# A change to a kernel

A Trainium2 kernel in raw Bass. Each change is traced through the code before it is run; then its result is given, and at the end why.

## The inputs

From the reference program:

~~~python
D_MODEL = 1024
BATCH = 1
SEQ = 256
DEPTH = 2
N_MIXERS = 2
N_ATTN_LAYERS = (DEPTH + 1) // 2
N_CONV_LAYERS = DEPTH // 2
N_HEADS = 8
QK_NOPE_DIM = 128
QK_ROPE_DIM = 64
QK_HEAD_DIM = QK_NOPE_DIM + QK_ROPE_DIM
V_HEAD_DIM = 128
Q_LORA_RANK = 768
KV_LORA_RANK = 256
ROPE_THETA = 10000.0
Q_BLOCK = 128
CONV_WIDTH = 31
CONV_DIM = D_MODEL
N_EXPERTS = 16
N_GROUPS = 4
EXPERTS_PER_GROUP = N_EXPERTS // N_GROUPS
TOP_K = 2
EXPERT_FF = 512
NORM_EPS = 1e-6
kernel_name = 'hybrid_mla_conformer_grouped_moe'
~~~

The reference program's inputs, by name, type and shape:

~~~text
x: float32 [1, 256, 1024]
c: float32 [1, 1024]
positions: int32 [1, 256]
ada_w: float32 [2, 1024, 6144]
ada_b: float32 [2, 6144]
norm1_g: float32 [2, 1024]
norm2_g: float32 [2, 1024]
mla_w_dqkv: float32 [1, 1024, 1088]
mla_q_norm_g: float32 [1, 768]
mla_w_uq: float32 [1, 768, 1536]
mla_kv_norm_g: float32 [1, 256]
mla_w_ukv: float32 [1, 256, 2048]
mla_qk_q_g: float32 [1, 192]
mla_qk_k_g: float32 [1, 192]
mla_w_o: float32 [1, 1024, 1024]
conv_pw1_w: float32 [1, 1024, 2048]
conv_pw1_b: float32 [1, 2048]
conv_dw_w: float32 [1, 31, 1024]
conv_dw_b: float32 [1, 1024]
conv_ln_g: float32 [1, 1024]
conv_ln_b: float32 [1, 1024]
conv_pw2_w: float32 [1, 1024, 1024]
conv_pw2_b: float32 [1, 1024]
router_w: float32 [1024, 16]
router_bias: float32 [16]
moe_w_gate: float32 [2, 16, 1024, 512]
moe_w_up: float32 [2, 16, 1024, 512]
moe_w_down: float32 [2, 16, 512, 1024]
~~~

## The kernel

This version passes the check below. Parts that the changes do not touch are left out, as marked.

~~~python
from contextlib import ExitStack
import concourse.bass as bass
from concourse import mybir
P = 128
D = 1024
T = 256
KD = D // P
NT = T // P
HEADS = 8
PAIRS = HEADS // 2
NOPE = 128
ROPE = 64
QK = NOPE + ROPE
VD = 128
QR = 768
# ... lines 16 to 29 left out
RING = 3
SLOT_F = KD * 576
PIECE = 2048
# ... lines 33 to 40 stand in the diff
                  ("gq_nope", 1), ("gk_nope", 1), ("gq_rope", 1), ("gk_rope", 1), ("inv_freq", 1),
                  ("pw1_b", 2 * KD), ("dw_b", KD), ("ln_g", KD), ("ln_b", KD), ("pw2_b", KD), ("c", KD),
                  ("dw_w", KD * TAPS), ("router_w", KD * E)):
# ... lines 44 to 48 left out
for _name, _n in (("ident", P), ("ones", P), ("before", P), ("causal", 3 * P), ("rot", P), ("iota", SLOTS),
                  ("hsel", HEADS * HEADS), ("kpesel", HEADS), ("psel", PAIRS * HEADS),
# ... lines 51 to 59 left out
F32R = mybir.dt.float32r
TWO_PI = 6.283185307179586
PI_A = 6.28125
# ... lines 63 to 80 stand in the diff
    with ctx:
        def sb(name, shape, dt=F32):
            return ctx.enter_context(nc.sbuf_tensor(name, shape, dt))
        def sem(name):
            return ctx.enter_context(nc.semaphore(name))
        PS = ctx.enter_context(nc.psum_tensor("ps", [P, 8, 512], F32))
        ring = [sb(f"ring{s}", [P, SLOT_F]) for s in range(RING)]
        piece_hi = [sb(f"piece_hi{s}", [P, PIECE], F32R) for s in range(PBUF)]
        piece_lo = [sb(f"piece_lo{s}", [P, PIECE], F32R) for s in range(PBUF)]
        RX = sb("acts_split", [P, 2 * KD * T], F32R)
        XT = sb("XT", [P, KD, T])
        hT = sb("hT", [P, KD, T])
        V = sb("vecs", [P, NVEC])
        C = sb("consts", [P, NCON])
        rb = sb("router_bias", [P, E])
        mods = sb("mods", [P, 2, 48])
        gsc = sb("norm_gain", [P, 4, KD])
        sc = sb("silu_c", [P, KD])
        rstd = sb("rstd", [P, 512])
# ... lines 100 to 105 stand in the diff
            for s in shape:
                n *= s
            v = (WORK if of is None else of)[:, at:at + n]
            if len(shape) == 2:
                v = v.rearrange("p (a b) -> p a b", b=shape[1])
            if len(shape) == 3:
                v = v.rearrange("p (a b c) -> p a b c", b=shape[1], c=shape[2])
            return v
        xh, xl = view(0, KD, T, of=RX), view(KD * T, KD, T, of=RX)
        sq = view(0, KD, T)
        sq_rope = view(2048, PAIRS, T)
# ... lines 117 to 131 stand in the diff
        attn_sm = view(2304, 2, 8)
        hgT = view(0, KD, SLOTS + P)
        yT = view(5120, KD, SLOTS + P)
        small = view(5120, 2048)
        wperm = view(7168, NT, SLOTS)
        ysl = view(0, SB, D)
        wpT = view(10240, SB, T)
        sg = view(11264, FF)
        act = view(11776, FF)
        yb = view(12288, D)
        perm = view(0, NT, SLOTS, of=piece_hi[PBUF - 1])
        hch, hcl = view(0, KD, P, of=RX), view(KD * P, KD, P, of=RX)
        aTh, aTl = view(2048, KF, P, of=RX), view(2560, KF, P, of=RX)
        htokh, htokl = view(0, NT, D, of=RX), view(2048, NT, D, of=RX)
        upad = view(2048, KD, PADL + T)
# ... lines 147 to 160 stand in the diff
            return C[0:rows, CC[name] + at:CC[name] + at + n]
        ident, ones = con_("ident"), con_("ones")
        LT = range(2)
# ... lines 164 to 167 left out
        landed = [[sem(f"landed{ph}_{s}") for s in range(RING)] for ph in range(4)]
        hi_ready, lo_ready, piece_used = sems("hi_ready lo_ready piece_used", 4)
        raw_used, pool_used = sems("raw_used pool_used", 2)
        ada_summed, ada_pooled = sems("ada_summed ada_pooled")
        silu_c, ada_done, ada_stored, mods_ready = sems("silu_c ada_done ada_stored mods_ready")
        dve_seq, pool_seq, eps_ready = sems("dve_seq pool_seq eps_ready")
        resid = sem("residual_updated")
        norm_sq, norm_sum, norm_root, norm_scaled, h_ready, xh_ready, xl_ready = sems(
            "norm_sq norm_sum norm_root norm_scaled h_ready xh_ready xl_ready")
        angles, tables = sems("rope_angles rope_tables")
# ... lines 178 to 188 left out
        ln_sum, ln_mean, ln_centred, ln_sq, ln_var, ln_root, ln_scaled, ln_silu = sems(
# ... lines 190 to 227 left out
        def mixer_piece(mx, n):
            (kind, i), j = pieces[mx][n]
            raw = piece_raw(kind, i, j)
            if raw.shape[2] == ROPE:
                raw = raw.unsqueeze(2).to_broadcast([P, KD, 2, ROPE])
                hi, lo = (x.rearrange("p k (a n) -> p k a n", n=ROPE) for x in piece_bufs(n, KD, P))
            else:
                hi, lo = piece_bufs(n, raw.shape[1], raw.shape[2])
            return raw, hi, lo, (kind, i), j
        def moe_piece(j, i, end=False):
# ... lines 238 to 245 left out
            hi, lo = (x[b // 2][:, at:at + PIECE // 2].rearrange("p (k n) -> p k n", n=512)
                      for x in (piece_hi, piece_lo))
            return raw, hi, lo
        def upto(j, i, less=0):
# ... lines 250 to 260 left out
        def after(j, n=1):
# ... lines 262 to 267 left out
        def _(sp):
            def wait_consumed(mx, n):
                ph = 2 * mx
                us = units[mx]
                if us[n][0] == "ada" and us[n][1] in POOL_ADA:
                    sp.wait_ge(pool_used[mx], sum(u[0] == "ada" and u[1] in POOL_ADA for u in us[:n + 1]))
                else:
                    sp.wait_ge(raw_used[mx], sum(not (u[0] == "ada" and u[1] in POOL_ADA) for u in us[:n + 1]))
            def mixer_units(mx):
# ... lines 277 to 279 left out
                for n, (kind, i) in enumerate(units[mx]):
# ... lines 281 to 283 left out
                    elif mx:
                        sp.wait_ge(lo_ready[1], upto((inner, 3), 4 * s + 3) if s < 2 else upto((inner, 4), 3))
                    if kind == "pw1":
                        src = pw1.rearrange("(k p) (h n) -> h p k n", p=P, h=2)[:, :, :, 256 * i:256 * i + 256]
                        for half in range(2):
                            sp.dma_start(unit_ap(kind, i)[:, :, 256 * half:256 * half + 256],
                                         src[half]).then_inc(landed[ph][s], 16)
                    else:
                        sp.dma_start(unit_ap(kind, i), unit_source(kind, i)).then_inc(landed[ph][s], 16)
            def expert_unit(l, e, i, half):
                src = expert_w[i][l].rearrange("e (k p) n -> e p k n", p=P)
                src = src[bass.ds(e, 1)].rearrange("e p k n -> (e p) k n") if not isinstance(e, int) else src[e]
# ... lines 296 to 299 left out
                sp.dma_start(dst[part], src[part]).then_inc(landed[2 * l + 1][i], 16)
            def moe_units(l):
# ... lines 302 to 308 left out
                def step(j, final=False):
# ... lines 310 to 314 left out
                    for i in range(3):
# ... lines 316 to 319 left out
                        for half in range(2):
                            sp.wait_ge(lo_ready[2 * l + 1], upto(j, 4 * i + 2 * half + 1))
# ... lines 322 to 335 left out
        def wait_unit(eng, mx, u):
            n = at_of[u]
            per = [2 if v[0] == "pw1" else 1 for v in units[mx]]
            count = sum(per[m] for m in range(n + 1) if m % RING == n % RING)
            eng.wait_ge(landed[2 * mx][n % RING], 16 * count)
        @block.tensor
        def _(pe):
            mm = nc.tensor.matmul
            tr = nc.tensor.transpose
            def mm3(dst, lhs, rhs, start, stop):
# ... lines 346 to 363 stand in the diff
                    for k in (2 * i, 2 * i + 1):
                        ins = mm(PS[:, 4, 0:T], ones, sq[:, k, :], start=(k == 0), stop=(k == KD - 1))
                ins.then_inc(norm_sum, 1)
# ... lines 367 to 375 left out
            def lat():
                for n in range(5):
                    hi, lo = piece_bufs(n, KD, 256 if n < 4 else P)
# ... lines 379 to 383 left out
                    for m in range(2 if n < 4 else 1):
                        for k in range(KD):
                            if n == 0 and m == 0:
                                pe.wait_ge(xl_ready, k // 2 + 1)
# ... lines 388 to 404 left out
                mm(PS[:, 6, 0:T], con_("rot"), ropetmp[:, 1, :], start=True, stop=True).then_inc(kpe_rot, 1)
            def kv_piece(half):
                n = 5 + half
                _, hi, lo, _, _ = mixer_piece(0, n)
# ... lines 409 to 429 left out
            def q_piece(i):
                n = 7 + i
                _, hi, lo, _, _ = mixer_piece(0, n)
# ... lines 433 to 443 left out
            def k_stats():
# ... lines 445 to 448 left out
                mm(PS[0:HEADS, 5, 0:T], con_("kpesel", HEADS), kpe_sq, start=False, stop=True).then_inc(k_sum, 1)
# ... lines 450 to 458 left out
            def q_stats():
                pe.wait_ge(item_stored, 19)
                pe.wait_ge(bc_used, PAIRS)
# ... lines 462 to 476 left out
            def attn_scores(h):
# ... lines 478 to 484 left out
                for qb, at, n in ((0, 0, P), (1, P, 2 * P)):
                    q = slice(qb * P, (qb + 1) * P)
                    mm(b[:, at:at + n], qn[:, h, q], kn[:, h, 0:n], start=True, stop=False)
                    ins = mm(b[:, at:at + n], qr[r, g, q], kr[r, g, 0:n], start=False, stop=True)
                ins.then_inc(s_done, 1)
            def attn_values(h):
# ... lines 491 to 502 left out
                b = PS[:, 5 + h % 2, :]
                mm(b[:, 0:T], vt[:, 0, h * VD:(h + 1) * VD], pt[:, 0:T], start=True, stop=False)
                mm(b[:, P:T], vt[:, 1, h * VD:(h + 1) * VD], pt[:, T:T + P], start=False,
# ... lines 506 to 511 stand in the diff
                        for k in range(KD):
                            if i == 0 and m == 0:
                                free(k)
                            ins = mm3(PS[:, i, m * T:(m + 1) * T],
                                      (hi[:, k, m * P:(m + 1) * P], lo[:, k, m * P:(m + 1) * P]),
                                      (xh[:, k, :], xl[:, k, :]), k == 0, k == KD - 1)
# ... lines 518 to 520 left out
            def mixer0():
                pe.wait_ge(con_in, 16)
                pe.wait_ge(vec_in, 16)
                norm_sums(0)
                for a in range(4):
# ... lines 526 to 545 stand in the diff
                pe.wait_ge(glu_ready, c + 1)
                if c >= 2:
                    pe.wait_ge(conv_ready, c // 2 * 2)
                for j in range(PE_TAPS):
                    ins = mm(PS[:, 5 + c % 2, 0:T], diag[:, c % 2, j, :], upad[:, c, j:j + T], start=(j == 0),
                             stop=(j == PE_TAPS - 1))
                ins.then_inc(conv_pe, 1)
            def mixer1():
                norm_sums(2)
                for n in range(8):
                    i, half = divmod(n, 2)
                    _, hi, lo, _, _ = mixer_piece(1, n)
# ... lines 558 to 561 left out
                    for m in range(2):
                        for k in range(KD):
                            if n == 0 and m == 0:
                                pe.wait_ge(xl_ready, 4 + k // 2 + 1)
                            ins = mm3(PS[:, b, m * T:(m + 1) * T],
                                      (hi[:, k, m * P:(m + 1) * P], lo[:, k, m * P:(m + 1) * P]),
                                      (xh[:, k, :], xl[:, k, :]), k == 0, k == KD - 1)
                    ins.then_inc(glu_done, 1)
                    pe.wait_ge(glu_done, n + 1)
                    pe.sem_inc(piece_used[2], 1)
# ... lines 572 to 581 stand in the diff
                ins.then_inc(ln_sum, 1)
                for k in range(KD):
                    pe.wait_ge(ln_sq, k // 2 + 1)
                    ins = mm(PS[:, 5, 0:T], ones, sq[:, k, :], start=(k == 0), stop=(k == KD - 1))
                ins.then_inc(ln_var, 1)
# ... lines 587 to 593 stand in the diff
                            pe.wait_ge(h_ready, 8 * n + k + 1)
                        ins = mm(PS[:, 0, t * E:(t + 1) * E], hT[:, k, t * P:(t + 1) * P],
                                 vcol("router_w", k * E, E), start=(k == 0), stop=(k == KD - 1))
                ins.then_inc(logits_done, 1)
                for i in range(4):
                    t, half = divmod(i, 2)
                    if i >= 2:
                        pe.wait_ge(htokl_ready, 4 * l + i - 1)
                    for j in range(4):
                        ins = tr(PS[:, 5 + i % 2, j * P:(j + 1) * P],
                                 hT[:, half * 4 + j, t * P:(t + 1) * P], ident)
                    ins.then_inc(htok_done, 1)
                pe.wait_ge(picks_ready, l + 1)
                picks = [small[:, 256 + t * E:256 + (t + 1) * E] for t in range(NT)]
                b = PS[:, 1, :]
                mm(b[:, 0:E], con_("before"), picks[0], start=True, stop=True)
                mm(b[:, E:2 * E], con_("before"), picks[1], start=True, stop=False)
                mm(b[:, E:2 * E], ones, picks[0], start=False, stop=True)
                for t in range(NT):
                    ins = mm(b[0:E, 64:64 + P], picks[t], ones, start=(t == 0), stop=(t == NT - 1))
# ... lines 614 to 619 left out
                mm(b[0:E, 65:66], con_("tri16", E, 0, E), n16, start=True, stop=True).then_inc(offs_done, 1)
# ... lines 621 to 625 left out
                for k in range(KD):
                    if k == 0:
                        pe.wait_ge(perm_ready, 2 * l + NT)
# ... lines 629 to 636 left out
                pe.wait_ge(wperm_ready, 2 * l + NT)
# ... lines 638 to 654 left out
                def gate_up(j, first, second=False):
# ... lines 656 to 658 left out
                    for i in range(8):
# ... lines 660 to 664 left out
                        _, hi, lo = moe_piece(j, i)
                        pe.wait_ge(lo_ready[ph], upto(j, i))
# ... lines 667 to 676 left out
                def down(j, of, end=False):
                    for i in range(4):
                        half, q = divmod(i, 2)
                        p = i if end else i + 8
                        _, hi, lo = moe_piece(j, p, end)
                        pe.wait_ge(lo_ready[ph], upto(j, p))
# ... lines 683 to 723 left out
        def _(act_e):
            A = nc.scalar.activation
# ... lines 726 to 732 left out
            A(sc[:], vcol("c", 0, KD), ACT.Silu).then_inc(silu_c, 1)
            def norm(n):
                for i in range(4):
# ... lines 736 to 741 left out
                    A(sq[:, 2 * i:2 * i + 2, :], XT[:, 2 * i:2 * i + 2, :], ACT.Square).then_inc(norm_sq, 1)
                act_e.wait_ge(norm_sum, n + 1)
                A(root[:, 0:T], PS[:, 4, 0:T], ACT.Sqrt, bias=eps[:, 0:1], scale=1.0 / D).then_inc(norm_root, 1)
# ... lines 745 to 757 stand in the diff
                if n >= PBUF:
                    act_e.wait_ge(piece_used[2 * mx], n - PBUF + 1)
                elif mx:
                    act_e.wait_ge(piece_used[1], upto((inner_blocks(act_e, 0), 4), 3))
                A(h, raw, ACT.Copy).then_inc(hi_ready[2 * mx], 1)
            def root_of(dst, src, n):
                return A(dst, src, ACT.Sqrt, bias=eps[0:dst.shape[0], 0:1], scale=1.0 / n)
            def two(b):
                return PS[:, b, :].rearrange("p (a t) -> p a t", t=T)
            def store_lat(n):
                act_e.wait_ge(item_done, n + 1)
                if n < 4:
                    A(latT[:, 2 * n:2 * n + 2, :], two(n), ACT.Copy)
                    A(sq[:, 2 * n:2 * n + 2, :], two(n), ACT.Square).then_inc(item_stored, 1)
                else:
                    A(latT[:, 8, :], PS[:, 4, 0:T], ACT.Copy)
                    A(kpe_sq, PS[:, 4, 0:T], ACT.Square).then_inc(item_stored, 1)
            def store_k(n, pair):
# ... lines 776 to 779 left out
                A(kn[:, ks, :], two(n % 4), ACT.Identity, scale=vcol("gk_nope"))
                A(sq[:, ks, :], two(n % 4), ACT.Square).then_inc(item_stored, 1)
            def store_v(n, t, half):
                act_e.wait_ge(item_done, n + 1)
                A(vt[:, t, half * 512:(half + 1) * 512], PS[:, n % 4, :], ACT.Copy).then_inc(item_stored, 1)
            def store_q(i):
# ... lines 786 to 790 left out
                dst, s, gain = ((qn[:, 2 * g:2 * g + 2, :], sq[:, 2 * g:2 * g + 2, :], "gq_nope") if i < 4 else
                                (qr[:, 2 * g:2 * g + 2, :], sq_rope[:, 2 * g:2 * g + 2, :], "gq_rope"))
                A(dst, two(n % 4), ACT.Identity, scale=vcol(gain))
# ... lines 794 to 800 stand in the diff
                    hi(0, n + 3)
                    store_lat(n)
                act_e.wait_ge(lat_sum, 1)
# ... lines 804 to 806 left out
                A(sin_t, sin_t, ACT.Sin).then_inc(tables, 1)
                A(cos_t, cos_t, ACT.Sin, bias=eps[:, 1:2], scale=-1.0).then_inc(tables, 1)
                for i in (3, 0, 1, 2):
                    act_e.wait_ge(lat_ready, {3: 1, 0: 2, 1: 3, 2: 4}[i])
                    A(xh[:, 2 * i:2 * i + 2, :], latT[:, 2 * i:2 * i + 2, :], ACT.Copy).then_inc(lath_ready, 1)
                n = 5
                for half in range(2):
# ... lines 814 to 816 left out
                    for t in range(NT):
# ... lines 818 to 821 left out
                root_of(root[0:HEADS, 0:T], PS[0:HEADS, 5, 0:T], QK).then_inc(k_root, 1)
# ... lines 823 to 828 left out
                root_of(root[0:HEADS, 0:T], PS[0:HEADS, 5, 0:T], QK).then_inc(q_root, 1)
                for h in range(HEADS):
# ... lines 831 to 834 left out
                    for i, (at, n) in enumerate(((0, P), (P, 2 * P))):
                        A(attn_p[:, h % 2, at:at + n], attn_s[:, h % 2, at:at + n], ACT.Exp,
# ... lines 837 to 840 left out
                    A(attn_pt[:, h % 2, :], PS[:, 2 + h % 2, 0:3 * P], ACT.Copy).then_inc(pt_stored, 1)
                    act_e.wait_ge(o_done, h + 1)
                    A(xh[:, h, :], PS[:, 5 + h % 2, 0:T], ACT.Copy).then_inc(oh_ready, 1)
                for n in range(13, 17):
# ... lines 845 to 851 stand in the diff
                    for n in (2 * i + 3, 2 * i + 4):
                        if n < 8:
                            hi(1, n)
                    act_e.wait_ge(glu_done, 2 * i + 2)
                    for a in range(2):
# ... lines 857 to 859 left out
                        A(sig[:, c % 4, :], PS[:, (2 * i + 1) % 4, a * T:(a + 1) * T], ACT.Sigmoid,
                          bias=vcol("pw1_b", KD + c)).then_inc(glu_sig, 1)
                act_e.wait_ge(ln_sum, 1)
                A(rstd[:, T:2 * T], PS[:, 4, 0:T], ACT.Copy, scale=1.0 / D).then_inc(ln_mean, 1)
                for i in range(4):
                    act_e.wait_ge(ln_centred, i + 1)
                    A(sq[:, 2 * i:2 * i + 2, :], cacc[:, 2 * i:2 * i + 2, :], ACT.Square).then_inc(ln_sq, 1)
                act_e.wait_ge(ln_var, 1)
                A(root[:, 0:T], PS[:, 5, 0:T], ACT.Sqrt, bias=eps[:, 0:1], scale=1.0 / D).then_inc(ln_root, 1)
                for k in range(KD):
# ... lines 870 to 876 stand in the diff
                ph = 2 * l + 1
                norm(ph)
                act_e.wait_ge(logits_done, l + 1)
                A(small[:, 0:2 * E], PS[:, 0, 0:2 * E], ACT.Sigmoid).then_inc(scores_ready, 1)
                for i in range(4):
                    t, half = divmod(i, 2)
                    act_e.wait_ge(htok_done, 4 * l + i + 1)
                    A(htokh[:, t, half * 512:(half + 1) * 512], PS[:, 5 + i % 2, :],
                      ACT.Copy).then_inc(htokh_ready, 1)
                def hi_m(j, i, end=False):
                    raw, h, _ = moe_piece(j, i, end)
# ... lines 888 to 893 left out
                    else:
                        act_e.wait_ge(piece_used[ph], upto(j, i, 2 * PBUF))
                    A(h, raw, ACT.Copy).then_inc(hi_ready[ph], 1)
                for i in range(4):
                    hi_m((None, 1), i)
                for k in range(KD):
                    act_e.wait_ge(gather_done, 8 * l + k + 1)
                    A(hgT[:, k, 0:SLOTS], PS[:, (5, 6, 4, 0)[k % 4], :], ACT.Copy).then_inc(gather_stored, 1)
                act_e.wait_ge(table_ready, l + 1)
                inner = inner_blocks(act_e, l)
                def slot_in(j):
                    s0 = block_slot(act_e, l, j)
                    A(hch, hgT[:, :, bass.ds(s0, P)], ACT.Copy).then_inc(hch_ready[l], 1)
                def y_out(j):
                    act_e.wait_ge(ytt_done[l], nth(j, 2, -1))
                    s0 = block_slot(act_e, l, j)
                    A(yT[:, 0:4, bass.ds(s0, P)], PS[:, 5, :].rearrange("p (m c) -> p m c", c=P),
                      ACT.Copy).then_inc(yta_stored[l], 1)
                def act_high(j):
                    act_e.wait_ge(att_done[l], nth(j))
                    for half in range(2):
                        A(aTh[:, 2 * half:2 * half + 2, :],
                          PS[:, 2, 256 * half:256 * half + 256].rearrange("p (m c) -> p m c", c=P),
                          ACT.Copy).then_inc(ath_ready[l], 1)
                def y_store(j, half, piece):
                    act_e.wait_ge(piece_used[ph], piece)
                    A(yb[:, 512 * half:512 * half + 512], PS[:, 3 + half, :], ACT.Copy).then_inc(y_stored[l], 1)
                def silu(j):
                    act_e.wait_ge(piece_used[ph], upto(j, 3))
                    A(sg, PS[:, 0, :], ACT.Silu).then_inc(silu_done[l], 1)
# ... lines 924 to 926 left out
                def step(j, second=False, last=False):
# ... lines 928 to 941 left out
                    if not last:
                        act_e.wait_ge(piece_used[ph], upto(j, 7))
# ... lines 944 to 955 left out
                act_e.wait_ge(piece_used[ph], upto(one, 7))
# ... lines 957 to 967 left out
                for half in range(2):
                    y_store(final, half, upto(after(final), 2 * half + 1))
                y_out(final)
                for i in range(8):
                    s, half = divmod(i, 2)
                    act_e.wait_ge(ysl_done, 8 * l + i + 1)
                    A(ysl[:, s, half * 512:(half + 1) * 512], PS[:, 5 + i % 2, :],
                      ACT.Copy).then_inc(ysl_stored, 1)
# ... lines 976 to 980 left out
        def _(pool):
# ... lines 982 to 987 left out
                pool.wait_ge(pool_seq, seq[0])
            def ada(mx, a):
# ... lines 990 to 1000 stand in the diff
                    if k < KD - 1:
                        step(nc.gpsimd.tensor_tensor(acc, acc, tmp, ALU.add))
                nc.gpsimd.tensor_tensor(acc, acc, tmp, ALU.add).then_inc(ada_pooled, 1)
                pool.wait_ge(ada_pooled, n + 1)
# ... lines 1005 to 1011 stand in the diff
            for c in range(KD):
                if c >= 2:
                    pool.wait_ge(conv_pe, c - 1)
                for j in range(PE_TAPS):
                    ins = nc.gpsimd.tensor_scalar(diag[:, c % 2, j, :], ident, vcol("dw_w", c * TAPS + j), 1.0,
# ... lines 1017 to 1023 stand in the diff
            v = nc.vector
            seq = [0]
            def tick(ins):
                seq[0] += 1
                ins.then_inc(dve_seq, 1)
            def step(ins):
                tick(ins)
# ... lines 1031 to 1047 stand in the diff
                    ins = v.scalar_tensor_tensor(out=acc, in0=w[:, k, :], scalar=sc[:, k:k + 1], in1=acc,
                                                 op0=ALU.mult, op1=ALU.add)
                    if k < KD - 1:
                        step(ins)
# ... lines 1052 to 1066 stand in the diff
            def norm(n):
                dve.wait_ge(norm_root, n + 1)
                step(v.reciprocal(rstd[:, 0:T], root[:, 0:T]))
                for i in range(4):
                    ks = slice(2 * i, 2 * i + 2)
                    v.tensor_tensor(hT[:, ks, :], XT[:, ks, :], bc(rstd[:, 0:T].unsqueeze(1), [P, 2, T]),
                                    ALU.mult).then_inc(norm_scaled, 1)
            def split_x(src, his, base, signal, order=(0, 1, 2, 3)):
                for n, i in enumerate(order):
                    dve.wait_ge(his, base + n + 1)
                    ks = slice(2 * i, 2 * i + 2)
                    v.tensor_tensor(xl[:, ks, :], src[:, ks, :], xh[:, ks, :].bitcast(F32),
                                    ALU.subtract).then_inc(signal, 1)
            def lo(mx, n):
                raw, h, l_, u, j = mixer_piece(mx, n)
                dve.wait_ge(hi_ready[2 * mx], n + 1)
                v.tensor_tensor(l_, raw, h.bitcast(F32), ALU.subtract).then_inc(lo_ready[2 * mx], 1)
                if j == pieces_of(u) - 1:
                    dve.wait_ge(lo_ready[2 * mx], n + 1)
                    dve.sem_inc(raw_used[mx], 1)
            def residual(bank, k, gate):
                at = (k % 2) * T
                return v.scalar_tensor_tensor(out=XT[:, k, :], in0=PS[:, bank, at:at + T], scalar=gate,
                                              in1=XT[:, k, :], op0=ALU.mult, op1=ALU.add)
            def rope_tables():
                dve.wait_ge(pos_in, 16)
                dve.wait_ge(vec_in, 16)
                ang, n = ropetmp[:, 0, :], ropetmp[:, 1, :]
                step(v.tensor_copy(sin_t, posi))
                step(v.tensor_scalar(ang, sin_t, vcol("inv_freq"), None, ALU.mult))
                step(v.tensor_scalar(n, ang, 1.0 / TWO_PI, MAGIC, ALU.mult, ALU.add))
                step(v.tensor_scalar(n, n, MAGIC, None, ALU.subtract))
                for part in (PI_A, PI_B, PI_C):
                    step(v.scalar_tensor_tensor(out=ang, in0=n, scalar=-part, in1=ang, op0=ALU.mult, op1=ALU.add))
                step(v.tensor_scalar(ang, ang, 3.1415925, -3.1415925, ALU.min, ALU.max))
                v.tensor_copy(sin_t, ang).then_inc(angles, 1)
                step(v.tensor_scalar(n, ang, -1.0, None, ALU.mult))
                v.tensor_tensor(cos_t, ang, n, ALU.max).then_inc(angles, 1)
            def latents():
# ... lines 1106 to 1123 left out
                v.tensor_tensor(krope, krope, ropetmp[:, 0, :], ALU.add).then_inc(krope_ready, 1)
            def scale_keys():
                dve.wait_ge(krope_ready, 1)
                for i in range(PAIRS):
                    dve.wait_ge(bc_done, i + 1)
                    b = PS[:, 5 + i % 2, :].rearrange("p (a t) -> p a t", t=T)
                    ks = kn[:, 2 * i:2 * i + 2, :]
                    v.tensor_tensor(ks, ks, b, ALU.mult)
                    for a in range(2):
                        r = slice(ROPE * a, ROPE * a + ROPE)
                        ins = v.tensor_tensor(kr[r, i, :], krope[r, :], b[r, a, :], ALU.mult)
                    ins.then_inc(bc_used, 1)
            def queries():
                dve.wait_ge(q_root, 1)
                v.reciprocal(rstd[0:HEADS, 0:T], root[0:HEADS, 0:T]).then_inc(q_recip, 1)
                for i in range(2):
# ... lines 1140 to 1144 left out
                    v.tensor_tensor(qs, qs, ropetmp, ALU.add).then_inc(q_ready, 1)
                    dve.wait_ge(q_ready, i + 1)
                dve.wait_ge(q_turned, 1)
                v.tensor_scalar(kq_rstd, PS[:, 6, 0:2 * HEADS], SCALE, None, ALU.mult).then_inc(rq_ready, 1)
                dve.wait_ge(rq_ready, 1)
            def softmax(h):
                s, sm = attn_s[:, h % 2, :], attn_sm[:, h % 2, :]
                dve.wait_ge(s_done, h + 1)
                for t, c in ((0, slice(0, P)), (1, slice(P, 3 * P))):
                    ins = v.scalar_tensor_tensor(out=s[:, c], in0=PS[:, h % 2, c],
                                                 scalar=kq_rstd[:, t * HEADS + h:t * HEADS + h + 1],
                                                 in1=con_("causal", 3 * P)[:, c], op0=ALU.mult, op1=ALU.add)
# ... lines 1157 to 1161 left out
            def normalise(h):
                sm = attn_sm[:, h % 2, :]
                dve.wait_ge(p_exp, 2 * h + 2)
                step(v.reciprocal(sm[:, 6:8], sm[:, 4:6]))
                p = attn_p[:, h % 2, :]
                v.tensor_scalar(p[:, 0:P], p[:, 0:P], sm[:, 6:7], None, ALU.mult)
                v.tensor_scalar(p[:, P:3 * P], p[:, P:3 * P], sm[:, 7:8], None, ALU.mult).then_inc(p_ready, 1)
            def o_low(h):
                dve.wait_ge(oh_ready, h + 1)
# ... lines 1171 to 1222 stand in the diff
            def conv_pair(i):
                cs = (2 * i, 2 * i + 1)
                for c in cs:
                    a = c % 2
                    dve.wait_ge(glu_sig, c + 1)
                    v.scalar_tensor_tensor(out=upad[:, c, PADL:], in0=PS[:, (2 * i) % 4, a * T:(a + 1) * T],
                                           scalar=vcol("pw1_b", c), in1=sig[:, c % 4, :], op0=ALU.add,
                                           op1=ALU.mult).then_inc(glu_ready, 1)
                dve.wait_ge(glu_ready, cs[1] + 1)
                for c in cs:
                    j = PE_TAPS
                    tick(v.tensor_scalar(cacc[:, c, :], upad[:, c, j:j + T], vcol("dw_w", c * TAPS + j),
                                         vcol("dw_b", c), ALU.mult, ALU.add))
                for j in range(PE_TAPS + 1, TAPS):
                    for c in cs:
                        dve.wait_ge(dve_seq, seq[0] - 1)
                        tick(v.scalar_tensor_tensor(out=cacc[:, c, :], in0=upad[:, c, j:j + T],
                                                    scalar=vcol("dw_w", c * TAPS + j), in1=cacc[:, c, :],
                                                    op0=ALU.mult, op1=ALU.add))
                dve.wait_ge(dve_seq, seq[0])
                for c in cs:
                    dve.wait_ge(conv_pe, c + 1)
                    v.tensor_tensor(cacc[:, c, :], cacc[:, c, :], PS[:, 5 + c % 2, 0:T],
# ... lines 1246 to 1267 stand in the diff
                    ks = slice(2 * i, 2 * i + 2)
                    v.tensor_tensor(cacc[:, ks, :], cacc[:, ks, :], bc(rstd[:, T:2 * T].unsqueeze(1), [P, 2, T]),
                                    ALU.subtract).then_inc(ln_centred, 1)
                for k in range(KD):
                    tick(v.tensor_scalar(XT[:, k, :], XT[:, k, :], gate_bias[:, k:k + 1], None, ALU.add))
                dve.wait_ge(ln_root, 1)
                step(v.reciprocal(rstd[:, 0:T], root[:, 0:T]))
                for i in range(4):
                    ks = slice(2 * i, 2 * i + 2)
                    v.tensor_tensor(cacc[:, ks, :], cacc[:, ks, :], bc(rstd[:, 0:T].unsqueeze(1), [P, 2, T]),
                                    ALU.mult).then_inc(ln_scaled, 1)
                split_x(cacc, xh_ready, 8, xl_ready)
                for n in range(8, 12):
                    lo(1, n)
                for k in range(KD):
                    dve.wait_ge(proj_done[1], k // 2 + 1)
                    residual(k // 2, k, mods[:, 1, 16 + k:17 + k]).then_inc(resid, 1)
            def route(l):
# ... lines 1286 to 1338 left out
                v.tensor_scalar(n16, c16[:, 0:1], P + 0.5, 1.0, ALU.is_gt, ALU.add).then_inc(count_rows, 1)
# ... lines 1340 to 1349 left out
                for t in range(NT):
                    step(v.tensor_scalar(perm[:, t, :], iota, sa[:, t:t + 1], None, ALU.is_equal))
                    v.scalar_tensor_tensor(out=perm[:, t, :], in0=iota, scalar=sb_[:, t:t + 1], in1=pf[:, t, :],
                                           op0=ALU.is_equal, op1=ALU.add).then_inc(perm_ready, 1)
# ... lines 1354 to 1377 left out
                for t in range(NT):
                    wp = wperm[:, t, :]
                    step(v.tensor_scalar(wp, iota, sa[:, t:t + 1], wa[:, t:t + 1], ALU.is_equal, ALU.mult))
                    tmp = rstd if t == 0 else root
                    step(v.tensor_scalar(tmp[:], iota, sb_[:, t:t + 1], wb[:, t:t + 1], ALU.is_equal, ALU.mult))
                    v.tensor_tensor(wp, wp, tmp[:], ALU.add).then_inc(wperm_ready, 1)
            def moe(l):
# ... lines 1385 to 1401 left out
                def lo_m(j, i, end=False):
                    raw, h, l_ = moe_piece(j, i, end)
                    dve.wait_ge(hi_ready[ph], upto(j, i))
# ... lines 1405 to 1422 left out
                def multiply(j):
                    dve.wait_ge(silu_done[l], nth(j))
                    dve.wait_ge(piece_used[ph], upto(j, 7))
# ... lines 1426 to 1460 left out
                for k in range(KD):
                    dve.wait_ge(moe_done, 4 * l + k // 2 + 1)
                    residual(k // 2, k, mods[:, l, 40 + k:41 + k]).then_inc(resid, 1)
# ... lines 1464 to 1467 left out
def kernel(**inputs):
# ... lines 1469 to 1511 left out
    uq = f["mla_w_uq"][0].reshape(QR, HEADS, QK)
# ... lines 1513 to 1540 left out
~~~

## The check

Each version is built for the chip and then run in the instruction-level simulator with its race detector on. The run must end, and the outputs must be finite and agree with the reference within bounds. A version can fail by a data race, a semaphore race, a deadlock, NaN or inf, wrong values, a read of memory that it has not written, or a refusal by the build. The simulator fills memory that was never written with NaN and refuses most reads of bytes that still belong to an earlier tile.

## Change 1, to the kernel above

~~~diff
--- before.py
+++ after.py
@@ -33,8 +33,8 @@
 PBUF = 3
 MAXB = E + 3
 NTAB = 2 * MAXB + 2
-NWORK = 14864
-PE_TAPS = 10
+NWORK = 13840
+PE_TAPS = 14
 VC = {}
 _at = 0
 for _name, _n in (("norm1", 2 * KD), ("norm2", 2 * KD), ("ada_b", 2 * 48), ("q_norm", KQ), ("kv_norm", KKV),
@@ -63,18 +63,20 @@
 PI_B = 0.0019350051879882812
 PI_C = TWO_PI - PI_A - PI_B
 MAGIC = 12582912.0
-NA_PRE = 18
-POOL_ADA = [5, 8, 11, 14, 17, 19, 22]
-ADA_ORDER = ([4, 6, 7, 5, 9, 10, 8, 12, 13, 11, 15, 16, 14, 17], [18, 20, 21, 19, 23, 22])
-ADA_ALL = [0, 1, 2, 3] + ADA_ORDER[0] + ADA_ORDER[1]
-def ada_acc_id(a):
-    return (a < 4, a % 2)
+POOL_ADA = [4, 6, 8, 10, 12, 14, 16, 18, 21, 23]
+DVE_ADA = [a for a in range(24) if a not in POOL_ADA]
+ADA_GROUPS = ((0, 4), (4, 12), (12, 19), (19, 24))
+ADA_MIXER1 = 19
 def pieces_of(u):
     return 3 if u == ("dqkv", 1) else 2
 def unit_plan():
-    first = [("ada", j) for j in range(4)] + [("dqkv", 0), ("dqkv", 1), ("ukv", 0)]
-    first += [("uq", i) for i in range(3)] + [("ada", j) for j in range(4, NA_PRE)] + [("wo", 0), ("wo", 1)]
-    second = [("pw1", i) for i in range(4)] + [("ada", j) for j in range(NA_PRE, 24)] + [("pw2", 0), ("pw2", 1)]
+    def ada(*a):
+        return [("ada", i) for i in a]
+    first = ada(0, 1, 2, 3) + [("dqkv", 0), ("dqkv", 1)] + ada(4, 5) + [("ukv", 0)] + ada(6, 7) + [("uq", 0)]
+    first += ada(8, 9) + [("uq", 1)] + ada(10, 11) + [("uq", 2)] + ada(12, 13) + [("wo", 0)] + ada(14, 15)
+    first += [("wo", 1)] + ada(16, 17, 18)
+    second = [("pw1", 0)] + ada(19) + [("pw1", 1)] + ada(20) + [("pw1", 2)] + ada(21) + [("pw1", 3)] + ada(22, 23)
+    second += [("pw2", 0), ("pw2", 1)]
     return first, second
 def build(nc, xT, vec, con, rbias, pos, ada_w, w_dqkv, w_uq, w_ukv, w_o, pw1, pw2, w_gate, w_up, w_down, out):
     ctx = ExitStack()
@@ -100,6 +102,7 @@
         root = sb("root", [P, 512])
         eps = sb("eps", [P, 2])
         tab = sb("block_table", [1, 2, NTAB], I32)
+        pool_acc = sb("pool_acc", [P, 2, 512])
         WORK = sb("work", [P, NWORK])
         def view(at, *shape, of=None):
             n = 1
@@ -117,15 +120,15 @@
         kpe_sq = view(2048, T)
         latT = view(3072, 9, T)
         kn = view(5376, HEADS, T)
-        kr = view(7424, PAIRS, T)
-        vt = view(8448, NT, HEADS * VD)
-        qn = view(10496, HEADS, T)
-        qr = view(12544, PAIRS, T)
-        sin_t, cos_t = view(13568, T), view(13824, T)
-        ropetmp = view(14080, 2, T)
-        krope = view(14592, T)
+        kr = view(3072, PAIRS, T)
+        vt = view(7424, NT, HEADS * VD)
+        qn = view(9472, HEADS, T)
+        qr = view(11520, PAIRS, T)
+        sin_t, cos_t = view(12544, T), view(12800, T)
+        ropetmp = view(13056, 2, T)
+        krope = view(13568, T)
         posi = krope.bitcast(I32)
-        kq_rstd = view(14848, 16)
+        kq_rstd = view(13824, 16)
         attn_s = view(0, 2, 3 * P)
         attn_p = view(768, 2, 3 * P)
         attn_pt = view(1536, 2, 3 * P)
@@ -147,14 +150,13 @@
         cacc = view(4352, KD, T)
         sig = view(6400, 4, T)
         diag = view(7424, 2, PE_TAPS, P)
-        gate_bias = view(9984, KD)
+        gate_bias = view(7424 + 2 * PE_TAPS * P, KD)
         hflat = hT[:].rearrange("p k t -> p (k t)")
         def ada_acc(a):
-            if a < 4:
-                return WORK[:, 10496 + 512 * (a % 2):10496 + 512 * (a % 2) + 512]
             if a in POOL_ADA:
-                return hflat[:, 1024:1536]
-            return hflat[:, 512 * (a % 2):512 * (a % 2) + 512]
+                return pool_acc[:, 0, :]
+            b = DVE_ADA.index(a) % 2
+            return WORK[:, 9472 + 512 * b:9472 + 512 * b + 512] if a < 4 else hflat[:, 512 * b:512 * b + 512]
         def vcol(name, i=0, n=1):
             return V[:, VC[name] + i:VC[name] + i + n]
         def con_(name, n=P, at=0, rows=P):
@@ -346,18 +348,18 @@
                 mm(dst, lhs[0], rhs[0], start=start, stop=False)
                 mm(dst, lhs[1], rhs[0], start=False, stop=False)
                 return mm(dst, lhs[0], rhs[1], start=False, stop=stop)
-            ada_n = [0]
             def ada(a):
                 if a in POOL_ADA:
                     pe.wait_ge(ada_pooled, POOL_ADA.index(a) + 1)
                 else:
-                    pe.wait_ge(ada_summed, sum(b not in POOL_ADA for b in range(a + 1)))
-                if ada_n[0]:
-                    pe.wait_ge(ada_stored, ada_n[0])
+                    pe.wait_ge(ada_summed, DVE_ADA.index(a) + 1)
+                group = [g for g, (first, _) in enumerate(ADA_GROUPS) if first == a]
+                if group and group[0]:
+                    pe.wait_ge(ada_stored, group[0])
                 for m in range(4):
-                    ins = mm(PS[:, 7, m:m + 1], ada_acc(a)[:, m * P:(m + 1) * P], ones[:, 0:1], start=True, stop=True)
+                    ins = mm(PS[:, 7, 4 * a + m:4 * a + m + 1], ada_acc(a)[:, m * P:(m + 1) * P], ones[:, 0:1],
+                             start=True, stop=True)
                 ins.then_inc(ada_done, 1)
-                ada_n[0] += 1
             def norm_sums(n):
                 for i in range(4):
                     pe.wait_ge(norm_sq, 4 * n + i + 1)
@@ -506,6 +508,8 @@
                    stop=True).then_inc(o_done, 1)
             def project(mx, first, free):
                 for i in range(4):
+                    if mx == 0 and i:
+                        ada(13 + i)
                     _, hi, lo, _, _ = mixer_piece(mx, first + i)
                     piece_in(2 * mx, first + i)
                     for m in range(2):
@@ -526,20 +530,25 @@
                     ada(a)
                 lat()
                 kv_piece(0)
+                ada(4)
                 kv_piece(1)
+                ada(5)
                 k_stats()
                 for i in range(6):
                     q_piece(i)
                     if i == 1:
                         k_broadcast()
+                    if i:
+                        ada(5 + i)
                 q_stats()
                 for h in range(HEADS):
                     attn_scores(h)
                     if h:
                         attn_values(h - 1)
-                    for a in ADA_ORDER[0][2 * h:2 * h + 2]:
-                        ada(a)
+                    if h in (2, 5):
+                        ada(11 + h // 3)
                 attn_values(HEADS - 1)
+                ada(13)
                 project(0, 13, lambda k: pe.wait_ge(ol_ready, k + 1))
             def conv(c):
                 pe.wait_ge(diag_ready, c + 1)
@@ -572,10 +581,13 @@
                     if half and i:
                         conv(2 * i - 2)
                         conv(2 * i - 1)
+                        if i < 3:
+                            ada(18 + i)
+                ada(21)
                 conv(6)
                 conv(7)
-                for a in ADA_ORDER[1]:
-                    ada(a)
+                ada(22)
+                ada(23)
                 for k in range(KD):
                     pe.wait_ge(conv_ready, k + 1)
                     ins = mm(PS[:, 4, 0:T], ones, cacc[:, k, :], start=(k == 0), stop=(k == KD - 1))
@@ -587,7 +599,11 @@
                 project(1, 8, lambda k: pe.wait_ge(xl_ready, 8 + k // 2 + 1))
             def moe(l):
                 ph, n = 2 * l + 1, 2 * l + 1
+                if l == 0:
+                    ada(17)
                 norm_sums(n)
+                if l == 0:
+                    ada(18)
                 for t in range(NT):
                     for k in range(KD):
                         if t == 0:
@@ -745,13 +761,16 @@
                 l, w = divmod(n, 2)
                 act_e.wait_ge(mods_ready, n + 1)
                 for k in range(KD):
+                    if k % 2 == 0 and n % 2 == 0 and k:
+                        split_pair(hT, h_ready, KD * n, k // 2 - 1)
                     act_e.wait_ge(norm_scaled, 4 * n + k // 2 + 1)
                     A(hT[:, k, :], hT[:, k, :], ACT.Identity, bias=mods[:, l, 24 * w + k:24 * w + k + 1],
                       scale=gsc[:, n, k:k + 1]).then_inc(h_ready, 1)
-            def split_x(src, done, base):
-                for i in range(4):
-                    act_e.wait_ge(done, base + 2 * i + 2)
-                    A(xh[:, 2 * i:2 * i + 2, :], src[:, 2 * i:2 * i + 2, :], ACT.Copy).then_inc(xh_ready, 1)
+                if n % 2 == 0:
+                    split_pair(hT, h_ready, KD * n, 3)
+            def split_pair(src, done, base, i):
+                act_e.wait_ge(done, base + 2 * i + 2)
+                A(xh[:, 2 * i:2 * i + 2, :], src[:, 2 * i:2 * i + 2, :], ACT.Copy).then_inc(xh_ready, 1)
             def hi(mx, n):
                 raw, h, _, u, _ = mixer_piece(mx, n)
                 wait_unit(act_e, mx, u)
@@ -794,7 +813,6 @@
                 A(s, two(n % 4), ACT.Square).then_inc(item_stored, 1)
             def mixer0():
                 norm(0)
-                split_x(hT, h_ready, 0)
                 for n in range(3):
                     hi(0, n)
                 for n in range(5):
@@ -845,7 +863,6 @@
                     hi(0, n)
             def mixer1():
                 norm(2)
-                split_x(hT, h_ready, 2 * KD)
                 for n in range(3):
                     hi(1, n)
                 for i in range(4):
@@ -870,7 +887,8 @@
                     act_e.wait_ge(ln_scaled, k // 2 + 1)
                     A(cacc[:, k, :], cacc[:, k, :], ACT.Silu, bias=vcol("ln_b", k),
                       scale=vcol("ln_g", k)).then_inc(ln_silu, 1)
-                split_x(cacc, ln_silu, 0)
+                    if k % 2:
+                        split_pair(cacc, ln_silu, 0, k // 2)
                 for n in range(8, 12):
                     hi(1, n)
             def moe(l):
@@ -990,11 +1008,9 @@
                 wait_unit(pool, mx, ("ada", a))
                 n = POOL_ADA.index(a)
                 if n:
-                    pool.wait_ge(ada_done, max(ADA_ALL.index(POOL_ADA[n - 1]) + 1, 1))
-                if a == min(x for x in ADA_ORDER[mx] if x in POOL_ADA):
-                    pool.wait_ge(xl_ready, 4 * mx + 4)
+                    pool.wait_ge(ada_done, POOL_ADA[n - 1] + 1)
                 w = unit_ap("ada", a)
-                acc, tmp = ada_acc(a), hflat[:, 1536:2048]
+                acc, tmp = pool_acc[:, 0, :], pool_acc[:, 1, :]
                 step(nc.gpsimd.tensor_scalar(acc, w[:, 0, :], sc[:, 0:1], 1.0, ALU.mult, ALU.mult))
                 for k in range(1, KD):
                     step(nc.gpsimd.tensor_scalar(tmp, w[:, k, :], sc[:, k:k + 1], 1.0, ALU.mult, ALU.mult))
@@ -1005,7 +1021,7 @@
                 pool.sem_inc(pool_used[mx], 1)
             pool.wait_ge(silu_c, 1)
             for a in POOL_ADA:
-                if a < NA_PRE:
+                if a < ADA_MIXER1:
                     ada(0, a)
             pool.wait_ge(con_in, 16)
             pool.wait_ge(resid, 2 * KD)
@@ -1017,7 +1033,7 @@
                                                   ALU.mult, ALU.mult)
                 ins.then_inc(diag_ready, 1)
             for a in POOL_ADA:
-                if a >= NA_PRE:
+                if a >= ADA_MIXER1:
                     ada(1, a)
         @block.vector
         def _(dve):
@@ -1031,17 +1047,13 @@
                 dve.wait_ge(dve_seq, seq[0])
             def bc(ap, shape):
                 return ap.to_broadcast(shape)
-            ada_sums, ada_stores = [0], [0]
             def ada_sum(mx, a):
                 wait_unit(dve, mx, ("ada", a))
                 if a == 0:
                     dve.wait_ge(silu_c, 1)
-                mine = [b for b in range(24) if b not in POOL_ADA]
-                n = mine.index(a)
-                if n >= 2:
-                    before = [b for b in mine[:n] if ada_acc_id(b) == ada_acc_id(a)]
-                    if before:
-                        dve.wait_ge(ada_done, ADA_ALL.index(before[-1]) + 1)
+                n = DVE_ADA.index(a)
+                if n >= 2 and a != 5:
+                    dve.wait_ge(ada_done, DVE_ADA[n - 2] + 1)
                 w, acc = unit_ap("ada", a), ada_acc(a)
                 step(v.tensor_scalar(acc, w[:, 0, :], sc[:, 0:1], None, ALU.mult))
                 for k in range(1, KD):
@@ -1052,15 +1064,14 @@
                 ins.then_inc(ada_summed, 1)
                 dve.wait_ge(ada_summed, n + 1)
                 dve.sem_inc(raw_used[mx], 1)
-            def ada_store(a):
-                l, j = divmod(a, 12)
-                ada_stores[0] += 1
-                dve.wait_ge(ada_done, ada_stores[0])
-                v.tensor_tensor(mods[:, l, 4 * j:4 * j + 4], PS[:, 7, 0:4],
-                                vcol("ada_b", 48 * l + 4 * j, 4), ALU.add).then_inc(ada_stored, 1)
-            def mods_for(n, upto):
+            def ada_store(g):
+                a, b = ADA_GROUPS[g]
+                dve.wait_ge(ada_done, b)
+                v.tensor_tensor(mods[:].rearrange("p l c -> p (l c)")[:, 4 * a:4 * b], PS[:, 7, 4 * a:4 * b],
+                                vcol("ada_b", 4 * a, 4 * (b - a)), ALU.add).then_inc(ada_stored, 1)
+                dve.wait_ge(ada_stored, g + 1)
+            def mods_for(n):
                 l, w = divmod(n, 2)
-                dve.wait_ge(ada_stored, upto)
                 v.scalar_tensor_tensor(out=gsc[:, n, :], in0=mods[:, l, 24 * w + 8:24 * w + 16], scalar=1.0,
                                        in1=vcol(("norm1", "norm2")[w], KD * l, KD), op0=ALU.add,
                                        op1=ALU.mult).then_inc(mods_ready, 1)
@@ -1171,52 +1182,55 @@
                 v.tensor_tensor(xl[:, h, :], PS[:, 5 + h % 2, 0:T], xh[:, h, :].bitcast(F32),
                                 ALU.subtract).then_inc(ol_ready, 1)
             def mixer0():
-                rope_tables()
+                ada_sum(0, 0)
+                ada_sum(0, 1)
                 norm(0)
-                ada_sum(0, 0)
-                for a in range(4):
-                    if a < 3:
-                        ada_sum(0, a + 1)
-                    ada_store(a)
-                mods_for(0, 4)
+                ada_sum(0, 2)
+                ada_sum(0, 3)
+                ada_store(0)
+                mods_for(0)
                 split_x(hT, xh_ready, 0, xl_ready)
                 dve.wait_ge(con_in, 16)
                 dve.wait_ge(rb_in, 16)
-                for n in range(5):
+                for n in range(3):
                     lo(0, n)
-                for n in range(5, 8):
+                rope_tables()
+                for n in range(3, 5):
+                    lo(0, n)
+                ada_sum(0, 5)
+                for n in range(5, 7):
                     lo(0, n)
                 latents()
+                lo(0, 7)
+                ada_sum(0, 7)
                 for n in range(8, 10):
                     lo(0, n)
                 dve.wait_ge(k_root, 1)
                 dve.wait_ge(lat_ready, 4)
                 v.reciprocal(rstd[0:HEADS, 0:T], root[0:HEADS, 0:T]).then_inc(k_recip, 1)
-                for n in range(10, 11):
+                scale_keys()
+                ada_sum(0, 9)
+                for n in range(10, 13):
                     lo(0, n)
-                scale_keys()
-                for n in range(11, 13):
-                    lo(0, n)
+                ada_sum(0, 11)
                 dve.wait_ge(bc_used, PAIRS)
                 queries()
                 for h in range(HEADS):
                     softmax(h)
-                    for a in ADA_ORDER[0][2 * h:2 * h + 2][:1]:
-                        if a not in POOL_ADA:
-                            ada_sum(0, a)
-                    normalise(h)
                     if h:
                         o_low(h - 1)
-                    for a in ADA_ORDER[0][2 * h:2 * h + 2][1:]:
-                        if a not in POOL_ADA:
-                            ada_sum(0, a)
-                    for a in ADA_ORDER[0][2 * h:2 * h + 2]:
-                        ada_store(a)
+                    normalise(h)
+                    if h == 3:
+                        ada_sum(0, 13)
                 o_low(HEADS - 1)
-                mods_for(1, NA_PRE)
-                mods_for(2, NA_PRE)
-                for n in range(13, 17):
+                for n in range(13, 15):
                     lo(0, n)
+                ada_sum(0, 15)
+                for n in range(15, 17):
+                    lo(0, n)
+                ada_sum(0, 17)
+                ada_store(1)
+                mods_for(1)
                 for k in range(KD):
                     dve.wait_ge(proj_done[0], k // 2 + 1)
                     residual(k // 2, k, mods[:, 0, 16 + k:17 + k]).then_inc(resid, 1)
@@ -1246,22 +1260,24 @@
                                     ALU.add).then_inc(conv_ready, 1)
             def mixer1():
                 step(v.memset(upad[:, :, 0:PADL], 0.0))
+                ada_store(2)
+                mods_for(2)
                 norm(2)
                 split_x(hT, xh_ready, 4, xl_ready)
-                for n in range(5):
+                for n in range(3):
                     lo(1, n)
+                ada_sum(1, 19)
+                for n in range(3, 5):
+                    lo(1, n)
+                ada_sum(1, 20)
                 for i in range(4):
                     for n in (2 * i + 5, 2 * i + 6):
                         if n < 8:
                             lo(1, n)
                     conv_pair(i)
-                for n, a in enumerate(ADA_ORDER[1]):
-                    if a not in POOL_ADA:
-                        ada_sum(1, a)
-                    if n:
-                        ada_store(ADA_ORDER[1][n - 1])
-                ada_store(ADA_ORDER[1][-1])
-                mods_for(3, 24)
+                ada_sum(1, 22)
+                ada_store(3)
+                mods_for(3)
                 step(v.tensor_tensor(gate_bias, mods[:, 1, 16:24], vcol("pw2_b", 0, KD), ALU.mult))
                 dve.wait_ge(ln_mean, 1)
                 for i in range(4):
~~~

### Trace

**Step 1, the hunks in order.**
- Constants: NWORK 14864 to 13840, PE_TAPS 10 to 14.
- Plan: new POOL_ADA, DVE_ADA, ADA_GROUPS; `unit_plan` interleaves ada units with weight units (ring slots, `landed`).
- `pool_acc` [P, 2, 512] added. WORK views kr, vt, qn, qr, sin_t, cos_t, ropetmp, krope, kq_rstd move. gate_bias moves behind the larger diag. `ada_acc` is remapped.
- PE: `ada` writes PS bank 7 columns 4a..4a+3 and waits on `ada_stored` only at a group's first a. The ada calls are spread over mixer0, project, mixer1 and moe(0).
- ACT: split copies move into norm and into the Silu loop (`xh_ready`).
- Pool: accumulates in `pool_acc` and waits on `ada_done`; the `xl_ready` wait is gone.
- DVE: `ada_sum`, `ada_store(g)`, `mods_for` and the orders of mixer0 and mixer1 change.

**Step 2, space and layout.** `pool_acc` adds 1024 floats and WORK loses 1024, so the net change is 0. The last mixer0 view is kq_rstd, 13824 + 16 = 13840, which is exactly NWORK. vt is 7424..9472, qn 9472..11520, qr 11520..12544, sin/cos up to 13056, ropetmp up to 13568, krope up to 13824. Diag ends at 7424 + 3584 = 11008, where gate_bias starts. The MoE view yb ends at 13312. Everything fits.

**Step 3, kr over latT.** kr is 3072..4096, which holds latT chunks 0 to 3. Can `scale_keys` overwrite them too early? ACT copies all four latT pairs to xh before its kv stores and before k_root. DVE waits `dve.wait_ge(k_root, 1)` and `lat_ready` 4 before `scale_keys`. The DVE reads belong to latents, earlier on the same queue; their lines are left out. Nothing printed contradicts the reuse.

**Step 4, ada accumulators.** For a < 4 they take WORK 9472..10496, under qn. ACT writes qn only in `store_q`, long after PE has run ada 0..3. DVE_ADA = [0,1,2,3,5,7,9,11,13,15,17,19,20,22].
- a=2 waits `ada_done` 1 and a=3 waits 2.
- a=5 is the first use of hflat. It follows split_x, which waited for ACT's xh copies, so hT has been read.
- a=7 waits 4, a=9 waits 6 (ada 5 done), a=11 waits 8, a=13 waits 10.

Each wait covers the previous user of the same half. Pool's a=6 waits 5 and a=8 waits 7, which covers the single `pool_acc[:, 0, :]`.

**Step 5, PE's ada order.** `ada_done` is used as an index, so PE must issue 0, 1, ..., 23. mixer0 gives 0..3, then 4, 5, then `ada(5 + i)` for i=1..5, which is 6..10. In the head loop `ada(11 + h // 3)` gives 11 at h=2 and 12 at h=5. Then comes 13, and project gives 14, 15, 16. moe(0) gives 17 and 18, and mixer1 gives 19, 20, 21, 22, 23. The order is monotone, so the counts mean what the waits assume.

**Step 6, the ring before attention.** Unit indices: ada4 = 6, ada5 = 7, ukv0 = 8, ada6 = 9, ada7 = 10, uq0 = 11, ada8 = 12, ada9 = 13, uq1 = 14, ada10 = 15, ada11 = 16, uq2 = 17. DVE runs lo(7) before ada_sum(7). Unit 11 refills the slot of unit 8, which lo(6) released, and units 9 and 10 need units 6 and 7, both already consumed. ada_sum(9) waits for PE's ada(5). lo(11) needs unit 17, which refills unit 14's slot after lo(10). Unit 15 needs pool's ada8, which needs PE's ada(6) after k_broadcast; that needs `k_recip`, given earlier on DVE. No cycle is found up to here.

**Step 7, bank 7 and `ada_stored`.** PE writes bank 7 and DVE reads it, and the Trainium skill's PSUM page says two engines on one bank × quadrant collide even at other columns, so the group wait is needed. What does it wait for? PE's lines are:
`group = [g for g, (first, _) in enumerate(ADA_GROUPS) if first == a]`
`pe.wait_ge(ada_stored, group[0])`
- a=4 gives g=1 and waits for 1. DVE runs `ada_store(0)` after ada_sum(0, 3), and it needs only `ada_done` 4. It is met.
- a=12 gives g=2 and waits for 2.
- a=19 gives g=3 and waits for 3.

The second increment comes from `ada_store(1)`.

**Step 8, who gives `ada_stored` 2 in time?** PE reaches ada(12) at h=5, after `attn_scores(5)` and `attn_values(4)`. At that point s_done is 6. DVE's mixer0 is printed whole. It calls `ada_store(0)` before split_x and `ada_store(1)` only after the head loop, after `o_low(HEADS - 1)`, lo(13)..lo(16), ada_sum(0, 15) and ada_sum(0, 17). During the heads `ada_stored` therefore stays at 1.

DVE by hand: at h=5 softmax(5) waits s_done 6, which is met. o_low(4) waits oh_ready 5, which comes from PE's attn_values(4) and ACT. normalise(5) waits for the exps of head 5. Then softmax(6) runs `dve.wait_ge(s_done, h + 1)`, that is 7. Only `attn_scores(6)` gives the seventh, and it stands behind ada(12) in PE's stream.

So PE waits for `ada_stored` 2 from DVE, and DVE waits for `s_done` 7 from PE. ACT stops at pt_done 6, since attn_values(5) is behind the same PE wait. Pool and SP feed neither semaphore. The cycle closes.

**Step 9, can another increment open it?** The only `.then_inc(ada_stored, 1)` printed is in `ada_store`. Calls from the unchanged left-out lines of queries or softmax would have to fit both the old per-a argument and the new group index, and the old mixer0 called it explicitly. `ada_store(1)` itself needs `ada_done` 12, which PE's ada(11) gives at h=2; only its place in DVE's order is late.

**Step 10, remaining places.** `ada_store(2)` at mixer1's start needs `ada_done` 19, given by PE's 17 and 18 in moe(0). ada(19) waits for 3, given there. `ada_store(3)` needs 24, after PE's ada(23). DVE's ada_sum(0, 17) waits DVE_ADA[8]+1 = 14, and PE's ada(13) stands before project, so that is consistent. ACT's splits moved into norm wait on its own `h_ready` and on DVE's `norm_scaled`, and the ones in the Silu loop on its own `ln_silu`, with no new cycle. Pool's diag still waits for `resid` 16, after the MoE readers of those bytes.

**Step 11, weighing.** No race or unwritten read was found before head 5. The stop there depends on no timing: every schedule reaches PE's wait for the second store with DVE unable to reach it. The forecast is a deadlock in mixer0's attention, between PE at ada(12) and DVE at softmax(6).

Verdict before the run: it deadlocks (chance of passing: 3 in 100).

### Result

The version failed with a data race.

~~~text
RaceCondition: Single-core race (core 0)
READ(ring1) without proper synchronization with prior op WRITE(ring1) that updates landed0_1 to 112, but this READ only waited on landed0_1 >= 96. The prior op is SDMA packets on HWDGE queue of SP (qSPDynamicHW) engines 0,1,2,3,4,5,6,7,8,9,10,11,12,13,14,15 (#19 on engine 0).
Prior Instruction I-88 :  SP DMACopy wait:S[raw_used0]>=13 out=[dt.float32@ring1_set:[[4608, 128], [512, 8], [1, 512]]] in=[dt.float32@ada_w_set+6291968:[[6144, 128], [786432, 8], [1, 512]]] queue=qSPDynamicHW mode=Copy oob_is_err=True cce_op=AluOpType.bypass single_packet=False ant_dge_precooked=True  update:S[landed0_1]+=16
Current Instruction I-5686 : DVE TensorScalarPtr wait:S[ada_done]>=8 out=[dt.float32@hT_set+512:[[2048, 128], [1, 512]]] in=[dt.float32@ring1_set:[[4608, 128], [1, 512]], dt.float32@silu_c_set:[[8, 128], [1, 1]]] op0=AluOpType.mult reverse0=False op1=AluOpType.bypass reverse1=False apply_transpose=False is_tensor_scalar_addr=False is_scalar_tensor_tensor=False is_tensor_tensor_scan=False negate_second_output=False  update:S[dve_seq]++1
~~~

## Trying a fix

The message: DVE's I-5686, which waits `ada_done` 8 and so is `ada_sum(0, 11)`, reads ring1 after `landed0_1` 96, but I-88 brings it to 112. Slot 1 holds units 1, 4, ..., 16, 19: unit 16 is ada11, unit 19 is ada13. Before unit 19, SP waits for `raw_used0` 13, which stands for units 0 to 16 without Pool's only if DVE releases in plan order. The new mixer0 runs `lo(0, 12)` first; it releases uq2, unit 17, as the thirteenth. `ada_sum(0, 11)` must stand between the releases of uq1 at `lo(0, 10)` and uq2. The other printed DVE orders match the plan. Steps 7 and 8 also hold: the second `ada_stored` must come from inside the head loop, after PE's `ada(11)` and before `softmax(6)`.

~~~diff
--- before.py
+++ after.py
@@ -1211,7 +1211,8 @@
                 scale_keys()
                 ada_sum(0, 9)
-                for n in range(10, 13):
+                lo(0, 10)
+                ada_sum(0, 11)
+                for n in range(11, 13):
                     lo(0, n)
-                ada_sum(0, 11)
                 dve.wait_ge(bc_used, PAIRS)
                 queries()
@@ -1223,4 +1224,5 @@
                     if h == 3:
                         ada_sum(0, 13)
+                        ada_store(1)
                 o_low(HEADS - 1)
                 for n in range(13, 15):
@@ -1230,5 +1232,4 @@
                     lo(0, n)
                 ada_sum(0, 17)
-                ada_store(1)
                 mods_for(1)
                 for k in range(KD):
~~~

The thirteenth `raw_used0` now follows the read of ada11. `ada_sum(0, 11)` needs PE's `ada(7)`, after piece 9, and needs neither `lo(0, 11)` nor `lo(0, 12)`. At h=3 `ada_store(1)` finds PE past `ada(11)`, since `softmax(3)` has waited for `s_done` 4, and PE's `ada(12)` at h=5 gets its count. Group 2 stays in bank 7 across moe(0), whose left-out lines may use that bank; that is the main remaining risk, beside the moved views. Chance of passing: 73 in 100.

The patched version passed the check.

The run confirms that both moves together pass; the patched version was not run on a chip, and neither move was tested alone. The patch cures the slot fault, adds no wait and keeps the whole plan. It gives up only that `lo(0, 11)` and `lo(0, 12)` could precede `ada_sum(0, 11)`. "must stand between" holds for this `unit_plan()`; changing the plan's order is another place to mend. The bank 7 worry rested on left-out lines; the check found no wrong values.

## Why change 1 failed

The rule that decides is in the code: a count reached on `raw_used` shows that a unit is free only if that unit's own release is among the increments counted. Here that asks DVE to release uq1, ada11 and uq2 in plan order. Before the change no ada unit stood between the uq units, and DVE took the uq pieces before any later ada unit. A chip would be harmed too, since nothing holds the DMA back and the sum can take ada 13's weights.

The second fault has its own rule: a store that one engine awaits inside the head loop has to stand, in the other engine's order, before any wait for an increment that the first engine gives only after it has passed its wait for the store.

The trace in hindsight. Step 6 missed the race. It listed ada11 = 16 and uq2 = 17, then closed on "No cycle is found up to here". It asked only whether each refill could start, never whether it could start too early. Counting releases would have shown the race: four ada sums, lo(1), lo(4), ada 5, lo(6), ada 7, lo(8), ada 9, lo(10), lo(12) make 13, with `ada_sum(0, 11)` still to come.

Step 11's "No race or unwritten read was found before head 5" rested on that unchecked count, so the verdict named the wrong kind of failure.

The deadlock of steps 7 and 8 holds on the printed code. It lies after the race, so no run reached it, and the patched version moves the store that closed it.

To carry over. When a change reorders units in a ring whose slots are freed by one counting semaphore, list the consumer's increments in its own program order and check that each refill's count is reached only after the unit that held that slot has been released.
